# A change to a kernel

A Trainium2 kernel in raw Bass for eight cores. Each change is traced through the code before it is run; then its result is given, and at the end why.

## The inputs

From the reference program:

~~~python
D_MODEL = 1024
BATCH = 8
SEQ = 2048
DEPTH = 1
EPS = 1e-6
MLA_HEADS = 8
MLA_NOPE = 64
MLA_ROPE = 32
MLA_VDIM = 64
MLA_Q_RANK = 384
MLA_KV_RANK = 256
MLA_QK = MLA_NOPE + MLA_ROPE
MLA_WIDTH = MLA_HEADS * MLA_VDIM
ROPE_THETA = 10000.0
Q_BLOCK = 128
GLA_HEADS = 4
GLA_DK = D_MODEL // 2
GLA_DV = D_MODEL
GLA_HK = GLA_DK // GLA_HEADS
GLA_HV = GLA_DV // GLA_HEADS
GLA_GATE_RANK = 16
GLA_GATE_NORM = 16.0
GLA_CHUNK = 64
SPLITS = (MLA_Q_RANK, MLA_KV_RANK, MLA_ROPE, MLA_WIDTH,
          GLA_DK, GLA_DK, GLA_DV, GLA_GATE_RANK, GLA_DV,
          D_MODEL, D_MODEL)
D_IN = sum(SPLITS)
def setup_inputs(seed: int = 0) -> dict:
    key = jax.random.key(seed)
    ks = jax.random.split(key, 20)
    def w(k, shape, fan_in):
        return jax.random.normal(k, shape, jnp.float32) * fan_in ** -0.5
    def gain(k, shape):
        return 1.0 + 0.02 * jax.random.normal(k, shape, jnp.float32)
    x = jax.random.normal(ks[0], (BATCH, SEQ, D_MODEL), jnp.float32)
    positions = (jnp.arange(SEQ, dtype=jnp.int32)[None, :]
                 + jax.random.randint(ks[1], (BATCH, 1), 0, 64, dtype=jnp.int32))
    return {
        'x': x,
        'positions': positions,
        'g_in': gain(ks[2], (DEPTH, D_MODEL)),
        'w_in': w(ks[3], (DEPTH, D_MODEL, D_IN), D_MODEL),
        'g_q': gain(ks[4], (DEPTH, MLA_Q_RANK)),
        'w_uq': w(ks[5], (DEPTH, MLA_Q_RANK, MLA_HEADS * MLA_QK), MLA_Q_RANK),
        'g_kv': gain(ks[6], (DEPTH, MLA_KV_RANK)),
        'w_ukv': w(ks[7], (DEPTH, MLA_KV_RANK, MLA_HEADS * (MLA_NOPE + MLA_VDIM)), MLA_KV_RANK),
        'w_gla_gate': w(ks[8], (DEPTH, GLA_GATE_RANK, GLA_DK), GLA_GATE_RANK),
        'b_gla_gate': 0.01 * jax.random.normal(ks[9], (DEPTH, GLA_DK), jnp.float32),
        'g_gla': gain(ks[10], (DEPTH, GLA_HV)),
        'w_proj_mla': w(ks[11], (DEPTH, MLA_WIDTH, D_MODEL), MLA_WIDTH),
        'w_proj_gla': w(ks[12], (DEPTH, GLA_DV, D_MODEL), GLA_DV),
        'w_out': w(ks[13], (DEPTH, D_MODEL, D_MODEL), D_MODEL),
        'g_final': gain(ks[14], (D_MODEL,)),
    }
~~~

## The kernel

This version passes the check below. Parts that the changes do not touch are left out, as marked.

~~~python
import math
import numpy as np
import concourse.bass as bass
import concourse.mybir as mybir
from concourse.bass_utils import run_bass_kernel_spmd
F32 = mybir.dt.float32
BF16 = mybir.dt.bfloat16
I32 = mybir.dt.int32
AF = mybir.ActivationFunctionType
ALU = mybir.AluOpType
DSZ = {F32: 4, BF16: 2, I32: 4}
S = 2048
D = 1024
NT = 16
NC4 = 4
EPS = 1e-6
DIN = 6320
C_CQ, C_CKV, C_KR, C_ZM, C_QG, C_KG, C_VG, C_ALR, C_ZG, C_GM, C_GG = (
    0, 384, 640, 672, 1184, 1696, 2208, 3232, 3248, 4272, 5296)
NXB = 4
NPT = 3
UNITS = 40
SCALE = 96.0 ** -0.5
TWO_PI = 2 * math.pi
C1 = 6.28125
C2 = TWO_PI - C1
class Arena:
    def __init__(self, nc, nbytes):
        self.t = nc.alloc_sbuf_tensor("arena", [128, nbytes // 4], F32)
        self.nbytes = nbytes
        self.top = 0
        self.views = {F32: self.t}
    def at(self, off, dtype, n):
        sz = DSZ[dtype]
        assert off % 4 == 0 and off + n * sz <= self.nbytes, ("SBUF arena overflow", off, n * sz, self.nbytes)
        if dtype not in self.views:
            self.views[dtype] = self.t.bitcast(dtype)
        return self.views[dtype][:, off // sz: off // sz + n]
    def tile(self, dtype, n, align=64):
        off = (self.top + align - 1) // align * align
        self.top = off + n * DSZ[dtype]
        return self.at(off, dtype, n)
class Banks:
    def __init__(self, nc):
        self.full = [nc.alloc_semaphore(f"bank{b}_full") for b in range(8)]
        self.drained = [nc.alloc_semaphore(f"bank{b}_drained") for b in range(8)]
        self.n_full = [0] * 8
        self.n_drained = [0] * 8
        self.of = {}
    def take(self, key, b, drains=1, fills=1):
        before = self.n_drained[b]
        self.n_full[b] += fills
        self.n_drained[b] += drains
        self.of[key] = (b, self.n_full[b], before, self.n_drained[b])
class Engine:
    def __init__(self, e):
        self.e = e
        self.seen = {}
    def wait_ge(self, sem, value):
        if value > self.seen.get(sem.name, 0):
            self.seen[sem.name] = value
            self.e.wait_ge(sem, value)
def r3(ap, a):
    return ap.rearrange("p (a b) -> p a b", a=a)
def k3(dram2d):
    return dram2d.rearrange("(kc p) n -> p kc n", p=128)
PIECES = {"lat": 8, "sm": 8, "X1": 3, "X2": 3, "q": 3, "k": 2, "v": 4, "qg": 8, "kg": 8}
def group(key):
    n = PIECES[key[0]]
    return [("F", key, k) for k in range(n)]
def order_front():
    def quarters(c):
        q0 = group(("lat", c, 0)) + group(("lat", c, 1)) + [("ones", c, 0)]
        if c > 0:
            q0 += group(("k", 0, c - 1)) + group(("v", 0, c - 1))
        q0 += group(("lat", c, 2))
        q1 = [("ones", c, 1)] + group(("sm", c)) + [("ones", c, 2)] + group(("lat", c, 3))
        q2 = group(("lat", c, 4)) + [("ones", c, 3)]
        q3 = [("ones", c, 4)]
        if c < 3:
            q2 += group(("X1", c)) + group(("X2", c))
            q3 += group(("q", 0, c))
        return [q0, q1, q2, q3]
    out = [("rtr", 0, 0), ("rtr", 0, 1), ("xs", 0), ("xs", 1)]
    for t in range(NT):
# ... lines 86 to 93 left out
    for part in quarters(3):
        out += part
    return out
def attention_units():
    return [(p, c, hh, k) for p in range(4) for c in range(NC4) for hh in range(2) for k in range(2 * c + 2)]
N_QKG = (6, 7, 7, 12)
def order_attention():
    units = attention_units()
    qkg = [(w, l, c) for c in range(NC4) for l in range(4) for w in ("qg", "kg")]
    out = []
    fill, done, cost, total = [], 0, 0.0, 1.0
    def weight(u):
        p, c, hh, k = units[u]
        return 0.6 + 0.6 if k == 2 * c + 1 else 1.0
    for u in range(len(units) + 2):
        if u < len(units):
            if u % UNITS == 0:
# ... lines 111 to 119 left out
                groups += mine
                out += fill[done:]
                fill, done, cost = [f for g in groups for f in group(g)], 0, 0.0
                total = sum(weight(v) for v in range(u, u + UNITS))
            out.append(("S", u))
        if u >= 2:
            out.append(("PV", u - 2))
        if u < len(units):
            cost += weight(u)
            until = min(len(fill), int(math.ceil(len(fill) * cost / total)))
            out += fill[done:until]
            done = until
    return out
def order_gates():
    chains = [(c, l) for c in range(NC4) for l in range(4)]
    out = []
    for i in range(2 * NT):
        out.append(("vg", i // 2, i % 2))
        if i % 2 == 0:
            j = i // 2
            out += [("gate",) + chains[j], ("gexp",) + chains[j], ("gln",) + chains[j], ("scan",) + chains[j]]
            if j > 0:
                out += [("gexps",) + chains[j - 1], ("gmul",) + chains[j - 1]]
    out += [("gexps",) + chains[-1], ("gmul",) + chains[-1]]
    return out
def order_gla():
    zg = [("zg", m, c) for c in range(NC4) for m in range(8)]
# ... lines 147 to 150 left out
    for i in range(2 * NT + 3):
# ... lines 152 to 160 left out
        if 0 <= i - 3 < 2 * NT:
            out.append(("st2b", i - 3))
    return out + groups[done:]
def order_merge():
    return [(which, m, c) for which in ("ym", "yg") for m in range(8) for c in range(NC4)]
def build_program():
    nc = bass.Bass("TRN2", target_bir_lowering=False)
    def din(name, shape, dt=F32):
        return nc.dram_tensor(name, shape, dt, kind="ExternalInput").ap()
    x_d = din("x", [S, D])
    pos_d = din("pos", [128, NT], I32)
    gin_d = din("g_in", [1, D])
    win_d = din("w_in", [D, DIN])
    wsm_d = din("w_small", [D, 128])
    gq_d = din("g_q", [128, 3])
    wuq_d = din("w_uq", [384, 768])
    gkv_d = din("g_kv", [128, 2])
    wukv_d = din("w_ukv", [256, 1024])
    wgg_d = din("w_gla_gate", [16, 512])
    bgg_d = din("b_gla_gate", [128, 4])
    ggla_d = din("g_gla", [128, 2])
    wpm_d = din("w_proj_mla", [512, D])
    wpg_d = din("w_proj_gla", [D, D])
    wout_d = din("w_out", [D, D])
    gfin_d = din("g_final", [1, D])
    out_d = nc.dram_tensor("out", [S, D], F32, kind="ExternalOutput").ap()
    A = Arena(nc, 212736)
    psum = nc.alloc_psum_tensor("psum", [128, 4096], F32)
    psum_b = psum.bitcast(BF16)
    B = Banks(nc)
    def bank(i):
        return psum[:, i * 512:(i + 1) * 512]
    def bank2(i):
        return r3(psum[:, i * 512:(i + 2) * 512], 2)
    def bank_b(i):
        return psum_b[:, i * 1024:(i + 1) * 1024]
    hT = r3(A.tile(BF16, 8 * S), 8)
    slots = [A.tile(BF16, 4096) for _ in range(4)]
    off_oT = (A.top + 63) // 64 * 64
    oT = r3(A.tile(BF16, 4 * S), 4)
    junk = A.tile(BF16, D)
    ident_b = A.tile(BF16, 128)
    ident_f = A.tile(F32, 128)
    ones_b = A.tile(BF16, 128)
    maskb = A.tile(BF16, 128)
    mask01 = A.tile(BF16, 128)
    eps_t = A.tile(F32, 1)
    mhalf = A.tile(F32, 2)
    lnq_t = A.tile(F32, 1)
    sign_t = A.tile(F32, 1)
    gq_t = A.tile(F32, 3)
    gkv_t = A.tile(F32, 2)
    ggl_t = A.tile(F32, 2)
    nbg_t = A.tile(F32, 4)
    dec = r3(A.tile(F32, 4 * NT), 4)
    posi = A.tile(I32, NT)
    posf = A.tile(F32, NT)
    freqrow = A.tile(F32, 16)
    st0 = A.tile(F32, 3 * NT)
    ss4 = [A.tile(F32, 6) for _ in range(2)]
    iota_i = junk.bitcast(I32)[:, 0:128]
    base = (A.top + 63) // 64 * 64
    o_Q, o_V, o_PT, o_rc, o_K = 0, 16384, 28672, 34816, 38912
    o_cq, o_ckv, o_QR, o_wuq, o_wukv, o_qg, o_kg, o_end = 55296, 67584, 75776, 83968, 88576, 92672, 109056, 125440
    assert base + o_end <= A.nbytes, (base + o_end, A.nbytes)
    def at(off, dtype, n):
        return A.at(base + off, dtype, n)
    Qall = r3(at(o_Q, BF16, 4 * S), 4)
    alr = at(o_Q, F32, S)[96:128, :]
    wga = at(o_Q + 8192, F32, 512)[96:128, :]
    V = [r3(at(o_V + 6144 * i, BF16, NT * 192), NT) for i in range(2)]
    PT = [r3(at(o_PT + 2048 * i, BF16, 1024), 2) for i in range(NPT)]
    rc = [at(o_rc + 2048 * i, F32, 512) for i in range(2)]
    Kall = r3(at(o_K, BF16, 4 * S), 4)
    cqT = r3(at(o_cq, BF16, 3 * S), 3)
    ckvT = r3(at(o_ckv, BF16, 2 * S), 2)
    QR = [at(o_QR + 4096 * i, BF16, S) for i in range(2)]
    wuq = r3(at(o_wuq, BF16, 3 * 768), 3)
    wukv = r3(at(o_wukv, BF16, 2 * 1024), 2)
# ... lines 240 to 249 left out
    krt = [slots[i].bitcast(F32)[:, 1536:2048] for i in range(2)]
    xs = [at(o_qg + 4096 * i, F32, D) for i in range(NXB)]
    xn = [at(o_kg + 2048 * i, BF16, D) for i in range(2)]
    gin_bc = at(o_kg + 4096, F32, D)
    ropet = [at(o_kg + 8192 + 2048 * i, F32, 512) for i in range(4)]
    gA = [at(o_K + 2048 * i, F32, 512) for i in range(2)]
    gB = [at(o_K + 4096 + 2048 * i, F32, 512) for i in range(2)]
    gC = [at(o_K + 8192 + 2048 * i, F32, 512) for i in range(2)]
    rmask = at(o_K + 12288, F32, 512)
    kstt = [r3(at(o_K + 14336 + 512 * i, BF16, 256), 2) for i in range(2)]
    junk2 = [at(o_K + 15360 + 512 * i, BF16, 256) for i in range(2)]
    zu = [at(o_K + 1024 * i, BF16, 512) for i in range(3)]
    vg = r3(at(o_cq, BF16, NT * 1024), NT)
    Sbf = [[r3(at(o_wukv + 2048 * p + 1024 * i, BF16, 512), 2) for i in range(2)] for p in range(2)]
    zgT = r3(at(0, BF16, 8 * S), 8)
    Sst = [r3(at(32768 + 2048 * p, F32, 512), 2) for p in range(2)]
    AmT = [r3(at(36864 + 512 * i, BF16, 256), 2) for i in range(2)]
    kstT = [r3(at(37888 + 512 * i, BF16, 256), 2) for i in range(2)]
    ogn = [junk[:, 512 * i:512 * (i + 1)] for i in range(2)]
    mT = r3(at(o_qg, BF16, 8 * S), 8)
    woutb = r3(at(o_K, BF16, 8 * D), 8)
    yt = [at(32768 + 2048 * i, F32, 512) for i in range(2)]
    yu = [at(36864 + 1024 * i, BF16, 512) for i in range(2)]
    xf = [at(o_cq + 4096 * i, F32, D) for i in range(NXB)]
    oout = [at(o_cq + 16384 + 4096 * i, F32, D) for i in range(2)]
    gfin_bc = at(o_cq + 24576, F32, D)
    slots.append(at(o_cq + 28672, BF16, 4096))
    fst = st0
    UN = attention_units()
    FRONT, ATTN, GATES, GLA, MERGE = order_front(), order_attention(), order_gates(), order_gla(), order_merge()
    NU = len(UN)
    def unit_n0(u):
        p, c, hh, k = UN[u]
        return 256 if k == 2 * c + 1 else 0
    def block_of(u):
        p, c, hh, k = UN[u]
        return (p * NC4 + c) * 2 + hh
    def block_ends(u):
        p, c, hh, k = UN[u]
        return k == 2 * c + 1
    n_lat = n_misc = 0
    for st in FRONT + ATTN:
        if st[0] == "xt":
            B.take(st, 2 + st[1] % 2)
        elif st[0] == "rtr":
            B.take(st, n_misc % 2)
            n_misc += 1
        elif st[0] == "ones" and st[2] in (2, 4):
            B.take(st, 7)
        elif st[0] == "F" and st[2] == 0:
            if st[1][0] in ("lat", "sm"):
                B.take(st[1], 4 + n_lat % 3)
                n_lat += 1
            else:
                B.take(st[1], n_misc % 2)
                n_misc += 1
        elif st[0] == "S":
            B.take(st, 2 + 2 * (st[1] % 2))
        elif st[0] == "PV" and block_ends(st[1]):
            n = block_of(st[1])
            B.take(("O", n), 6 + n % 2, fills=0)
    evac = {}
    for st in GATES:
        if st[0] == "vg":
            B.take(st, len(evac) % 3)
            evac[st] = ("dve", "act")[len(evac) % 2]
        elif st[0] == "gate":
            B.take(st, 3 + (st[1] * 4 + st[2]) % 4)
    n_z = 0
    for st in GLA:
# ... lines 320 to 322 left out
        elif st[0] == "st0":
            B.take(("A", st[1]), 0)
            if st[1] // 2 < NT - 1:
                B.take(("kt", st[1]), 2)
        elif st[0] == "st1":
            B.take(("o", st[1]), 3 + st[1] % 2)
            if st[1] // 2 < NT - 1:
                B.take(("ps", st[1]), 5)
        elif st[0] == "st2b":
            B.take(("ot", st[1]), 6)
    for n, st in enumerate(MERGE):
        B.take(("y",) + st, (n % 2) * 2)
        B.take(("g",) + st, (n % 2) * 2 + 1)
    for t in range(NT):
        for hf in range(2):
            B.take(("f", t, hf), 4 + hf + 2 * (t % 2))
    sem = nc.alloc_semaphore
    d_cq = [sem(f"d_cq{j}") for j in range(3)]
    d_ckv, d_sm = sem("d_ckv"), sem("d_sm")
    d_slot = [sem(f"d_slot{i}") for i in range(5)]
    d_wuq, d_wukv = sem("d_wuq"), sem("d_wukv")
    n_loads = [0] * 5
    W = {}
    def load(name, slot, dram, c0, ncols, kcn, after):
        n_loads[slot] += 1
        W[name] = (slot, n_loads[slot], r3(slots[slot][:, 0:kcn * ncols], kcn), k3(dram)[:, :, c0:c0 + ncols], after)
    load("qg", 2, win_d, C_QG, 512, 8, None)
    load("kg", 3, win_d, C_KG, 512, 8, None)
    load("vg0", 0, win_d, C_VG, 512, 8, ("lat", 3, 2))
    load("vg1", 1, win_d, C_VG + 512, 512, 8, ("lat", 3, 4))
    load("zg0", 2, win_d, C_ZG, 512, 8, ("qg", 3, 3))
    load("zg1", 3, win_d, C_ZG + 512, 512, 8, ("kg", 3, 3))
    load("zm", 0, win_d, C_ZM, 512, 8, ("vg", NT - 1, 0))
    load("wpm", 1, wpm_d, 0, 1024, 4, ("vg", NT - 1, 1))
    load("gm0", 2, win_d, C_GM, 512, 8, ("zg", 3, 3))
    load("gm1", 3, win_d, C_GM + 512, 512, 8, ("zg", 7, 3))
    load("pg0", 4, wpg_d, 0, 512, 8, None)
    load("gg0", 0, win_d, C_GG, 512, 8, ("zm", 3, 3))
    load("pg1", 1, wpg_d, 512, 512, 8, ("y", "ym", 7, 3))
    load("gg1", 2, win_d, C_GG + 512, 512, 8, ("g", "ym", 3, 3))
    wcq = r3(slots[0][:, 0:8 * 384], 8)
    wckv = r3(slots[1][:, 0:2048], 8)
    wsm = r3(slots[1][:, 2048:3072], 8)
    g_const, v_const, g_vones, g_gcon = sem("g_const"), sem("v_const"), sem("g_vones"), sem("g_gcon")
    d_xs = [sem(f"d_xs{i}") for i in range(NXB)]
    d_gin, d_pos, d_small = sem("d_gin"), sem("d_pos"), sem("d_small")
    a_xss, a_xln, a_xrs, v_xn = sem("a_xss"), sem("a_xln"), sem("a_xrs"), sem("v_xn")
    v_ang, a_sin = sem("v_ang"), sem("a_sin")
    a_sq, p_ones, a_lln, a_lrs = sem("a_sq"), sem("p_ones"), sem("a_lln"), sem("a_lrs")
    g_w, g_lq, v_lkv = sem("g_w"), sem("g_lq"), sem("v_lkv")
    v_kr1, v_kr, g_qr = sem("v_kr1"), sem("v_kr"), sem("g_qr")
    d_k0 = [sem(f"d_k0_{c}") for c in range(NC4)]
    d_q0 = [sem(f"d_q0_{c}") for c in range(NC4)]
    d_k1 = sem("d_k1")
    d_q = [None] + [sem(f"d_q{p}") for p in range(1, 4)]
    p_pv, a_rln, a_rc = sem("p_pv"), sem("a_rln"), sem("a_rc")
    d_wga, d_gla = sem("d_wga"), sem("d_gla")
    a_gexp, a_gln, v_scan, a_dec, a_gB, a_gC = (
        sem("a_gexp"), sem("a_gln"), sem("v_scan"), sem("a_dec"), sem("a_gB"), sem("a_gC"))
    v_qmul, v_kmul = sem("v_qmul"), sem("v_kmul")
    v_kst, a_sbf, a_oss, g_oms, g_ors = sem("v_kst"), sem("a_sbf"), sem("a_oss"), sem("g_oms"), sem("g_ors")
    v_zm, g_wg, v_yu, v_mT = sem("v_zm"), sem("g_wg"), sem("v_yu"), sem("v_mT")
    d_gfin = sem("d_gfin")
    d_wout = [sem("d_wout0"), sem("d_wout1")]
    d_xf = [sem(f"d_xf{i}") for i in range(NXB)]
    a_fss, a_fln, a_frs, v_oo = sem("a_fss"), sem("a_fln"), sem("a_frs"), sem("v_oo")
    d_out = [sem("d_out0"), sem("d_out1")]
    def full(key):
        b, n, _, _ = B.of[key]
        return B.full[b], n
    def drained(key):
        b, _, _, after = B.of[key]
        return B.drained[b], after
    LAST_O = [("O", 30), ("O", 31)]
    LAST_OT = ("ot", 2 * NT - 1)
    def sp_program(engine):
        e = Engine(engine)
        def load_x(t):
            engine.dma_start(out=xs[t % NXB], in_=x_d[t * 128:(t + 1) * 128, :]).then_inc(d_xs[t % NXB], 16)
        engine.dma_start(out=posi, in_=pos_d).then_inc(d_pos, 16)
        load_x(0)
        engine.dma_start(out=gin_bc, in_=gin_d.to_broadcast([128, D])).then_inc(d_gin, 16)
        for t in range(1, NXB):
            load_x(t)
        engine.dma_start(out=gq_t, in_=gq_d).then_inc(d_small, 16)
        engine.dma_start(out=gkv_t, in_=gkv_d).then_inc(d_small, 16)
# ... lines 409 to 411 left out
        for c in range(NC4):
            sl = slice(c * 512, (c + 1) * 512)
            e.wait_ge(v_kr, c + 1)
            for hf in range(2):
                engine.dma_start(out=Kall[64 + 16 * hf:80 + 16 * hf, 0:2, sl], in_=krope[32 * hf:32 * hf + 16, sl].unsqueeze(1).to_broadcast([16, 2, 512])).then_inc(d_k0[c], 16)
            if c < 3:
                e.wait_ge(g_qr, 2 * c + 2)
                for h in range(2):
                    for hf in range(2):
                        engine.dma_start(out=Qall[64 + 16 * hf:80 + 16 * hf, h, sl], in_=QR[hf][16 * h:16 * h + 16, sl]).then_inc(d_q0[c], 16)
        e.wait_ge(*full(("rtr", 3, 0)))
        e.wait_ge(*full(("rtr", 3, 1)))
        for hf in range(2):
            engine.dma_start(out=Kall[64 + 16 * hf:80 + 16 * hf, 2:4, :], in_=krope[32 * hf:32 * hf + 16, :].unsqueeze(1).to_broadcast([16, 2, S])).then_inc(d_k1, 16)
        e.wait_ge(g_qr, 8)
        sl = slice(3 * 512, 4 * 512)
        for h in range(2):
            for hf in range(2):
                engine.dma_start(out=Qall[64 + 16 * hf:80 + 16 * hf, h, sl], in_=QR[hf][16 * h:16 * h + 16, sl]).then_inc(d_q0[3], 16)
        e.wait_ge(g_gcon, 1)
        engine.dma_start(out=wga[16:32, :], in_=wgg_d).then_inc(d_wga, 16)
        engine.dma_start(out=nbg_t, in_=bgg_d).then_inc(d_gla, 16)
        engine.dma_start(out=ggl_t, in_=ggla_d).then_inc(d_gla, 16)
        for p in range(1, 4):
            if p >= 2:
                e.wait_ge(p_pv, UNITS * (p - 1))
            for h in range(2 * p, 2 * p + 2):
                for hf in range(2):
                    engine.dma_start(out=Qall[64 + 16 * hf:80 + 16 * hf, h % 4, :], in_=QR[hf][16 * h:16 * h + 16, :]).then_inc(d_q[p], 16)
        e.wait_ge(*drained(LAST_OT))
        engine.dma_start(out=gfin_bc, in_=gfin_d.to_broadcast([128, D])).then_inc(d_gfin, 16)
# ... lines 443 to 452 left out
    def pool_program(engine):
        e = Engine(engine)
        TT = engine.tensor_tensor
        def load_slot(name):
            slot, _, dst, src, after = W[name]
            if after is not None:
                e.wait_ge(*full(after))
            engine.dma_start(out=dst, in_=src).then_inc(d_slot[slot], 16)
        engine.iota(iota_i, [[1, 128]], base=0, channel_multiplier=-1).then_inc(g_const, 1)
        for j in range(16):
            fj = float(np.float32(10000.0) ** np.float32(-j / 16.0))
            engine.memset(freqrow[:, j:j + 1], fj).then_inc(g_const, 1)
        for j in range(3):
            engine.dma_start(out=wcq[:, :, j * 128:(j + 1) * 128], in_=k3(win_d)[:, :, C_CQ + j * 128:C_CQ + (j + 1) * 128]).then_inc(d_cq[j], 16)
        engine.dma_start(out=wsm, in_=k3(wsm_d)).then_inc(d_sm, 16)
        engine.memset(eps_t, EPS).then_inc(g_const, 1)
        engine.memset(ones_b, 1.0).then_inc(g_const, 1)
        engine.memset(mhalf, -0.5).then_inc(g_const, 1)
        engine.memset(lnq_t, math.log(128.0 ** -0.5)).then_inc(g_const, 1)
        engine.memset(sign_t, 1.0).then_inc(g_const, 1)
        e.wait_ge(g_const, 22)
        engine.memset(sign_t[0:16, :], -1.0).then_inc(g_const, 1)
        engine.dma_start(out=wckv, in_=k3(win_d)[:, :, C_CKV:C_CKV + 256]).then_inc(d_ckv, 16)
        engine.memset(V[0][:, :, 64:128], 1.0).then_inc(g_vones, 1)
        def rotate(c):
            sl = slice(c * 512, (c + 1) * 512)
            e.wait_ge(*drained(("X1", c)))
            e.wait_ge(*drained(("X2", c)))
            TT(out=QR[0][:, sl], in0=ropet[0], in1=ropet[1], op=ALU.subtract).then_inc(g_qr, 1)
            TT(out=QR[1][:, sl], in0=ropet[2], in1=ropet[3], op=ALU.add).then_inc(g_qr, 1)
# ... lines 483 to 487 left out
            elif st == ("ones", 0, 1):
                e.wait_ge(d_small, 32)
                e.wait_ge(d_wuq, 16)
                TT(out=wuq, in0=wuq, in1=gq_t.unsqueeze(2).to_broadcast([128, 3, 768]), op=ALU.mult).then_inc(g_w, 1)
                e.wait_ge(d_wukv, 16)
                TT(out=wukv, in0=wukv, in1=gkv_t.unsqueeze(2).to_broadcast([128, 2, 1024]), op=ALU.mult).then_inc(g_w, 1)
            elif st == ("xt", 12):
                e.wait_ge(v_xn, 12)
                load_slot("qg")
                load_slot("kg")
            elif st[0] == "ones" and st[2] == 2:
                _, c, _ = st
                e.wait_ge(a_lrs, 2 * c + 1)
                for j in range(3):
                    e.wait_ge(*drained(("lat", c, j)))
                    sl = cqT[:, j, c * 512:(c + 1) * 512]
                    TT(out=sl, in0=sl, in1=rtmp[1], op=ALU.mult).then_inc(g_lq, 1)
            elif st[0] == "F" and st[1][0] == "X2" and st[2] == 2:
                rotate(st[1][1])
        e.wait_ge(v_kr, 4)
        e.wait_ge(*full(("ones", 3, 4)))
        e.wait_ge(v_lkv, 8)
        e.wait_ge(g_lq, 12)
        engine.memset(V[1][:, :, 64:128], 1.0).then_inc(g_vones, 1)
        load_slot("vg0")
        load_slot("vg1")
        e.wait_ge(*full(("rtr", 3, 0)))
        e.wait_ge(*full(("rtr", 3, 1)))
        e.wait_ge(g_vones, 2)
        engine.memset(wga, 0.0).then_inc(g_gcon, 1)
        e.wait_ge(g_gcon, 1)
        rotate(3)
        e.wait_ge(d_gla, 32)
        engine.tensor_scalar(out=nbg_t, in0=nbg_t, scalar1=-1.0, scalar2=None, op0=ALU.mult).then_inc(g_gcon, 1)
        load_slot("zg0")
        load_slot("zg1")
        e.wait_ge(p_pv, NU)
        engine.memset(rmask, 1.0).then_inc(g_gcon, 1)
        e.wait_ge(g_gcon, 3)
        engine.memset(r3(rmask, 4)[:, :, 0:1], 0.0).then_inc(g_gcon, 1)
        load_slot("zm")
        load_slot("wpm")
        for u in range(2 * NT):
            ss = ss4[u % 2]
            if u == 28:
                load_slot("gm0")
            e.wait_ge(a_oss, 2 * u + 2)
            engine.tensor_scalar(out=ss[:, 2:4], in0=ss[:, 0:2], scalar1=1.0 / 256, scalar2=EPS, op0=ALU.mult, op1=ALU.add).then_inc(g_oms, 1)
            e.wait_ge(g_oms, u + 1)
            TT(out=ss[:, 4:6], in0=ss[:, 2:4], in1=mhalf[:, 0:2], op=ALU.pow).then_inc(g_ors, 1)
        load_slot("gm1")
        e.wait_ge(*drained(LAST_OT))
        load_slot("pg0")
        load_slot("gg0")
        def gains(name):
            slot, n, w, _, _ = W[name]
            e.wait_ge(d_slot[slot], 16 * n)
            for par in range(2):
                half = w.rearrange("p (k two) n -> p k two n", two=2)[:, :, par, :]
                engine.tensor_scalar(out=half, in0=half, scalar1=ggl_t[:, par:par + 1], scalar2=None, op0=ALU.mult).then_inc(g_wg, 1)
        gains("pg0")
        e.wait_ge(v_zm, 16)
        for hf in range(2):
            engine.dma_start(out=woutb[:, :, hf * 512:(hf + 1) * 512], in_=k3(wout_d)[:, :, hf * 512:(hf + 1) * 512]).then_inc(d_wout[hf], 16)
        load_slot("gg1")
        load_slot("pg1")
        gains("pg1")
    def pe_program(engine):
        e = Engine(engine)
        def bank_free(key):
            b, _, before, _ = B.of[key]
            e.wait_ge(B.drained[b], before)
            return b
        def evacuated(key):
            e.wait_ge(*drained(key))
        def weights(name):
            slot, n, w, _, _ = W[name]
            e.wait_ge(d_slot[slot], 16 * n)
            return w
        def last_of(key, mm):
            mm.then_inc(full(key)[0], 1)
        def hT_ready(c):
            for t in range(4 * c, 4 * c + 4):
                evacuated(("xt", t))
# ... lines 572 to 624 left out
        for st in FRONT:
            if st[0] == "rtr":
                _, g, idx = st
                e.wait_ge(v_const, 2)
                e.wait_ge(a_sin, idx + 1)
                b = bank_free(st)
# ... lines 631 to 634 left out
            elif st[0] == "xt":
# ... lines 636 to 638 left out
                for kc in range(8):
                    mm = engine.transpose(out=bank_b(b)[:, kc * 128:(kc + 1) * 128], in_=xn[t % 2][:, kc * 128:(kc + 1) * 128], identity=ident_b)
                last_of(st, mm)
            elif st[0] == "F":
                piece(st[1], st[2])
            elif st[0] == "ones":
                _, c, j = st
                fin = ("ones", c, 2 if j < 3 else 4)
                b = B.of[fin][0]
                e.wait_ge(g_const, 23)
                e.wait_ge(a_sq, 5 * c + j + 1)
                if j in (0, 3):
                    bank_free(fin)
                mm = engine.matmul(bank(b), lhsT=ones_b, rhs=sq[n_ones % 4], start=(j in (0, 3)), stop=(j in (2, 4)))
                n_ones += 1
                mm.then_inc(B.full[b] if j in (2, 4) else p_ones, 1)
        for st in ATTN:
            if st[0] == "S":
                u = st[1]
                p, c, hh, k2 = UN[u]
                i = (2 * p + hh) % 4
                b = bank_free(st)
                if u < 2:
                    evacuated(("xt", NT - 1))
                    for cc, j in ((3, 2), (3, 3), (3, 4)):
                        evacuated(("lat", cc, j))
                    evacuated(("sm", 3))
                evacuated(("q", p, c))
                if p == 0:
                    e.wait_ge(d_q0[c], 64)
                else:
                    e.wait_ge(d_q[p], 64)
                for m in range(2):
                    kt = 2 * k2 + m
                    j = kt - 4 * c
                    n0 = 128 * j if j > 0 else 0
                    evacuated(("k", p, kt // 4))
                    if p == 0:
                        e.wait_ge(d_k0[kt // 4], 32)
                    else:
                        e.wait_ge(d_k1, 32)
                    mm = engine.matmul(bank(b + m)[:, n0:512], lhsT=Kall[0:96, i, kt * 128:(kt + 1) * 128], rhs=Qall[0:96, i, c * 512 + n0:(c + 1) * 512], start=True, stop=(j < 0))
                    if j >= 0:
                        mm = engine.matmul(bank(b + m)[:, n0:n0 + 128], lhsT=ident_b, rhs=maskb, start=False, stop=True)
                last_of(st, mm)
            elif st[0] == "PV":
                u = st[1]
                p, c, hh, k2 = UN[u]
                n = block_of(u)
                evacuated(("S", u))
                e.wait_ge(g_vones, 1 if p % 2 == 0 else 2)
                b = B.of["O", n][0]
                if k2 == 0:
                    bank_free(("O", n))
                for m in range(2):
                    kt = 2 * k2 + m
                    j = kt - 4 * c
                    n0 = 128 * j if j > 0 else 0
                    evacuated(("v", p, kt // 4))
                    mm = engine.matmul(bank(b)[:, n0:512], lhsT=V[p % 2][:, kt, 64 * hh:64 * hh + 128], rhs=PT[u % NPT][:, m, n0:512], start=(kt == 0), stop=(kt == 4 * c + 3))
                mm.then_inc(p_pv, 1)
            else:
                piece(st[1], st[2])
        for st in GATES:
            if st[0] == "vg":
                _, t, hp = st
                w = weights(("vg0", "vg1")[hp])
                b = bank_free(st)
                for kc in range(8):
                    mm = engine.matmul(bank(b), lhsT=hT[:, kc, t * 128:(t + 1) * 128], rhs=w[:, kc, :], start=(kc == 0), stop=(kc == 7))
                last_of(st, mm)
            elif st[0] == "gate":
                _, c, l = st
                e.wait_ge(d_wga, 16)
                evacuated(("sm", c))
                b = bank_free(st)
                last_of(st, engine.matmul(bank(b), lhsT=wga[:, l * 128:(l + 1) * 128], rhs=alr[:, c * 512:(c + 1) * 512], start=True, stop=True))
        for st in GLA:
            if st[0] in ("zg", "zm"):
                _, m, c = st
                w = weights("zm" if st[0] == "zm" else ("zg0", "zg1")[m // 4])
                b = bank_free(st)
                for kc in range(8):
                    mm = engine.matmul(bank(b), lhsT=w[:, kc, (m % 4) * 128:(m % 4 + 1) * 128], rhs=hT[:, kc, c * 512:(c + 1) * 512], start=(kc == 0), stop=(kc == 7))
                last_of(st, mm)
            elif st[0] == "st0":
# ... lines 725 to 730 left out
                for l in range(2):
                    mm = engine.matmul(bank(b)[:, l * 128:(l + 1) * 128], lhsT=kgT[:, 2 * p + l, tb], rhs=qgT[:, 2 * p + l, tb], start=True, stop=True)
                last_of(("A", u), mm)
                if t < NT - 1:
                    e.wait_ge(v_kst, u + 1)
                    b = bank_free(("kt", u))
                    for l in range(2):
                        mm = engine.transpose(out=bank_b(b)[:, l * 128:(l + 1) * 128], in_=kstT[u % 2][:, l, :], identity=ident_b)
                    last_of(("kt", u), mm)
            elif st[0] == "st1":
                u = st[1]
# ... lines 742 to 748 left out
                for l in range(2):
                    o_ap = bank(b)[:, l * 256:(l + 1) * 256]
                    h = 2 * p + l
                    mm = engine.matmul(o_ap, lhsT=AmT[u % 2][:, l, :], rhs=vg[:, t, h * 256:(h + 1) * 256], start=True, stop=(t == 0))
                    if t > 0:
                        mm = engine.matmul(o_ap, lhsT=qgT[:, h, tb], rhs=Sbf[p][t % 2][:, l, :], start=False, stop=True)
                last_of(("o", u), mm)
                if t < NT - 1:
                    evacuated(("kt", u))
                    b = bank_free(("ps", u))
                    for l in range(2):
                        h = 2 * p + l
                        mm = engine.matmul(bank(b)[:, l * 256:(l + 1) * 256], lhsT=kstt[u % 2][:, l, :], rhs=vg[:, t, h * 256:(h + 1) * 256], start=True, stop=True)
                    last_of(("ps", u), mm)
            elif st[0] == "st2b":
# ... lines 764 to 766 left out
                for kc in range(4):
                    mm = engine.transpose(out=bank_b(b)[:, kc * 128:(kc + 1) * 128], in_=ogn[u % 2][:, kc * 128:(kc + 1) * 128], identity=ident_b)
                last_of(("ot", u), mm)
        for st in MERGE:
# ... lines 771 to 776 left out
                e.wait_ge(v_zm, 16)
                for kc in range(4):
                    mm = engine.matmul(bank(b), lhsT=w[:, kc, m * 128:(m + 1) * 128], rhs=oT[:, kc, sl], start=(kc == 0), stop=(kc == 3))
            else:
                w = weights(("pg0", "pg1")[m // 4])
                e.wait_ge(g_wg, 2 * (m // 4) + 2)
                evacuated(LAST_OT)
                for kc in range(8):
                    mm = engine.matmul(bank(b), lhsT=w[:, kc, cols], rhs=zgT[:, kc, sl], start=(kc == 0), stop=(kc == 7))
            last_of(("y",) + st, mm)
            wg = weights((("gm0", "gm1") if which == "ym" else ("gg0", "gg1"))[m // 4])
            b = bank_free(("g",) + st)
            for kc in range(8):
                mm = engine.matmul(bank(b), lhsT=wg[:, kc, cols], rhs=hT[:, kc, sl], start=(kc == 0), stop=(kc == 7))
            last_of(("g",) + st, mm)
        for t in range(NT):
            e.wait_ge(v_mT, 28 + t // 4 + 1)
            for hf in range(2):
                e.wait_ge(d_wout[hf], 16)
                b = bank_free(("f", t, hf))
                for kc in range(8):
                    mm = engine.matmul(bank(b), lhsT=mT[:, kc, t * 128:(t + 1) * 128], rhs=woutb[:, kc, hf * 512:(hf + 1) * 512], start=(kc == 0), stop=(kc == 7))
                last_of(("f", t, hf), mm)
    def act_program(engine):
        e = Engine(engine)
        def filled(key):
            e.wait_ge(*full(key))
            return B.of[key][0]
        def evacuated(key):
            e.wait_ge(*drained(key))
        e.wait_ge(v_ang, 11)
        for idx in range(2):
            src = r3(ang[1][:, idx * 256:(idx + 1) * 256], NT).unsqueeze(2).to_broadcast([128, NT, 8, 16])
            engine.activation(out=rep[idx].rearrange("p (t h f) -> p t h f", t=NT, h=8), in_=src, func=AF.Sin).then_inc(a_sin, 1)
        e.wait_ge(v_const, 4)
        e.wait_ge(g_const, 23)
        n_sq = 0
        for st in FRONT:
            if st[0] == "xs":
                t = st[1]
                ss, ln, rs = (st0[:, 3 * t + k:3 * t + k + 1] for k in range(3))
                e.wait_ge(d_xs[t % NXB], 16 * (t // NXB + 1))
                engine.activation(out=junk, in_=xs[t % NXB], func=AF.Square, accum_out=ss).then_inc(a_xss, 1)
                e.wait_ge(a_xss, t + 1)
                engine.activation(out=ln, in_=ss, func=AF.Ln, scale=1.0 / D, bias=eps_t).then_inc(a_xln, 1)
                e.wait_ge(a_xln, t + 1)
                engine.activation(out=rs, in_=ln, func=AF.Exp, scale=-0.5).then_inc(a_xrs, 1)
            elif st[0] == "xc":
                t = st[1]
                b = filled(("xt", t))
                engine.activation(out=hT[:, :, t * 128:(t + 1) * 128], in_=r3(bank_b(b), 8), func=AF.Copy).then_inc(B.drained[b], 1)
            elif st[0] == "F" and st[1][0] == "lat" and st[2] == 7:
                _, c, j = st[1]
                b = filled(st[1])
                if n_sq >= 4:
                    cc, jj = divmod(n_sq - 4, 5)
                    if jj in (2, 4):
                        e.wait_ge(*full(("ones", cc, jj)))
                    else:
                        e.wait_ge(p_ones, 3 * cc + (0, 1, 1, 2, 2)[jj] + 1)
                engine.activation(out=sq[n_sq % 4], in_=bank(b), func=AF.Square).then_inc(a_sq, 1)
                n_sq += 1
                if j >= 3:
                    engine.activation(out=ckvT[:, j - 3, c * 512:(c + 1) * 512], in_=bank(b), func=AF.Copy).then_inc(B.drained[b], 1)
            elif st[0] == "ones" and st[2] in (2, 4):
                _, c, j = st
                b = filled(st)
                i = 0 if j == 2 else 2
                engine.activation(out=rtmp[i], in_=bank(b), func=AF.Ln, scale=1.0 / (384.0 if j == 2 else 256.0), bias=eps_t).then_inc(B.drained[b], 1)
# ... lines 846 to 850 left out
        for st in ATTN:
            if st[0] == "S":
                u = st[1]
                n0 = unit_n0(u)
                b = filled(st)
                if u >= NPT:
                    e.wait_ge(p_pv, u - NPT + 1)
                elif u == 0:
                    e.wait_ge(v_lkv, 8)
                    e.wait_ge(g_lq, 12)
                engine.activation(out=PT[u % NPT][:, :, n0:512], in_=bank2(b)[:, :, n0:512], func=AF.Exp, scale=SCALE).then_inc(B.drained[b], 1)
            elif st[0] == "PV" and block_ends(st[1]):
                u = st[1]
                b = B.of["O", n_o][0]
                slo = 64 if UN[u][2] == 0 else 0
                k = n_o % 2
                if n_o == 0:
# ... lines 868 to 877 left out
        e.wait_ge(p_pv, NU)
        e.wait_ge(g_gcon, 2)
        for st in GATES:
            if st[0] == "vg" and evac[st] == "act":
# ... lines 882 to 908 left out
        for st in GLA:
# ... lines 910 to 919 left out
            elif st[0] == "st0":
                u = st[1]
                if u // 2 < NT - 1:
                    b = filled(("kt", u))
                    if u >= 2:
                        filled(("ps", u - 2))
# ... lines 926 to 941 left out
        evacuated(LAST_OT)
        for n, st in enumerate(MERGE):
            b = filled(("g",) + st)
            engine.activation(out=yt[n % 2], in_=bank(b), func=AF.Tanh, scale=0.5).then_inc(B.drained[b], 1)
# ... lines 946 to 954 left out
    def dve_program(engine):
        e = Engine(engine)
        def filled(key):
            e.wait_ge(*full(key))
            return B.of[key][0]
        def evacuated(key):
            e.wait_ge(*drained(key))
        TT, TS, STT, CP = engine.tensor_tensor, engine.tensor_scalar, engine.scalar_tensor_tensor, engine.tensor_copy
        e.wait_ge(g_const, 17)
        e.wait_ge(d_pos, 16)
        CP(out=posf, in_=posi).then_inc(v_ang, 1)
        e.wait_ge(v_ang, 1)
        TT(out=r3(ang[0][:, 0:256], NT), in0=posf.unsqueeze(2).to_broadcast([128, NT, 16]), in1=freqrow.unsqueeze(1).to_broadcast([128, NT, 16]), op=ALU.mult).then_inc(v_ang, 1)
        e.wait_ge(v_ang, 2)
        TS(out=ang[0][:, 256:512], in0=ang[0][:, 0:256], scalar1=math.pi / 2, scalar2=None, op0=ALU.add).then_inc(v_ang, 1)
        e.wait_ge(v_ang, 3)
        TS(out=ang_i[2], in0=ang[0], scalar1=1.0 / TWO_PI, scalar2=None, op0=ALU.mult).then_inc(v_ang, 1)
        e.wait_ge(v_ang, 4)
        CP(out=ang[3], in_=ang_i[2]).then_inc(v_ang, 1)
        e.wait_ge(v_ang, 5)
        STT(out=ang[1], in0=ang[3], scalar=-C1, in1=ang[0], op0=ALU.mult, op1=ALU.add).then_inc(v_ang, 1)
        e.wait_ge(v_ang, 6)
        STT(out=ang[0], in0=ang[3], scalar=-C2, in1=ang[1], op0=ALU.mult, op1=ALU.add).then_inc(v_ang, 1)
        e.wait_ge(v_ang, 7)
        TS(out=ang[2], in0=ang[0], scalar1=math.pi, scalar2=-TWO_PI, op0=ALU.is_gt, op1=ALU.mult)
        TS(out=ang[3], in0=ang[0], scalar1=-math.pi, scalar2=TWO_PI, op0=ALU.is_lt, op1=ALU.mult).then_inc(v_ang, 1)
        e.wait_ge(v_ang, 8)
        TT(out=ang[1], in0=ang[0], in1=ang[2], op=ALU.add).then_inc(v_ang, 1)
        e.wait_ge(v_ang, 9)
        TT(out=ang[0], in0=ang[1], in1=ang[3], op=ALU.add).then_inc(v_ang, 1)
        e.wait_ge(v_ang, 10)
        TS(out=ang[1], in0=ang[0], scalar1=math.pi, scalar2=-math.pi, op0=ALU.min, op1=ALU.max).then_inc(v_ang, 1)
        TS(out=ident_f, in0=iota_i, scalar1=0, scalar2=None, op0=ALU.is_equal).then_inc(v_const, 1)
        e.wait_ge(v_const, 1)
        CP(out=ident_b, in_=ident_f).then_inc(v_const, 1)
        TS(out=maskb, in0=iota_i, scalar1=0, scalar2=-30000.0, op0=ALU.is_lt, op1=ALU.mult).then_inc(v_const, 1)
        TS(out=mask01, in0=iota_i, scalar1=0, scalar2=None, op0=ALU.is_ge).then_inc(v_const, 1)
        def piece_done(key):
            kind = key[0]
            if kind == "X2":
                c = key[1]
                sl = slice(c * 512, (c + 1) * 512)
                if c > 0:
                    e.wait_ge(g_qr, 2 * c)
                b = filled(("X1", c))
                TT(out=ropet[0], in0=bank(b), in1=cosT[:, sl], op=ALU.mult)
                TT(out=ropet[3], in0=bank(b), in1=sinT[:, sl], op=ALU.mult).then_inc(B.drained[b], 1)
                b = filled(("X2", c))
                TT(out=ropet[1], in0=bank(b), in1=sinT[:, sl], op=ALU.mult)
                TT(out=ropet[2], in0=bank(b), in1=cosT[:, sl], op=ALU.mult).then_inc(B.drained[b], 1)
            elif kind in ("q", "k"):
                _, p, c = key
                sl = slice(c * 512, (c + 1) * 512)
                if p >= 2:
                    e.wait_ge(p_pv, UNITS * (p - 1))
                dst = Qall if kind == "q" else Kall
                i = 2 * (p % 2)
                b = filled(key)
                CP(out=dst[0:64, i, sl], in_=bank(b)[0:64, :])
                CP(out=dst[0:64, i + 1, sl], in_=bank(b)[64:128, :]).then_inc(B.drained[b], 1)
            elif kind == "v":
                _, p, c = key
                e.wait_ge(g_vones, 1 + p % 2)
                if p >= 2:
                    e.wait_ge(p_pv, UNITS * (p - 1))
                b = filled(key)
                dst = V[p % 2][:, 4 * c:4 * c + 4, :].rearrange("p t (s e) -> p t s e", s=3)[:, :, 0:3:2, :]
                CP(out=dst, in_=bank(b).rearrange("p (t s e) -> p t s e", t=4, s=2)).then_inc(B.drained[b], 1)
            elif kind in ("qg", "kg"):
                _, l, c = key
                b = filled(key)
                if kind == "kg":
                    e.wait_ge(g_qr, 8)
                dst = qgT if kind == "qg" else kgT
                CP(out=dst[:, l, c * 512:(c + 1) * 512], in_=bank(b)).then_inc(B.drained[b], 1)
# ... lines 1030 to 1074 left out
        for st in ATTN:
            if st[0] == "PV" and block_ends(st[1]):
                p, c, hh, k2 = UN[st[1]]
                vlo, slo = (0, 64) if hh == 0 else (64, 0)
                b = B.of["O", n_o][0]
                e.wait_ge(a_rc, n_o + 1)
                TT(out=oT[vlo:vlo + 64, p, c * 512:(c + 1) * 512], in0=bank(b)[vlo:vlo + 64, :], in1=rc[n_o % 2][slo:slo + 64, :], op=ALU.mult).then_inc(B.drained[b], 1)
                n_o += 1
            elif st[0] == "F" and st[2] == PIECES[st[1][0]] - 1:
                piece_done(st[1])
        e.wait_ge(g_gcon, 4)
        for st in GATES:
            if st[0] == "vg" and evac[st] == "dve":
# ... lines 1088 to 1106 left out
        for st in GLA:
# ... lines 1108 to 1113 left out
            elif st[0] == "st0":
# ... lines 1115 to 1117 left out
                if t < NT - 1:
                    e.wait_ge(a_dec, 4 * (t // 4) + 2 * p + 2)
                    e.wait_ge(v_kmul, 4 * (t // 4) + 2 * p + 2)
                    if u >= 2:
                        filled(("kt", u - 2))
                    TT(out=kstT[u % 2], in0=kgT[:, 2 * p:2 * p + 2, tb], in1=dec[:, 2 * p:2 * p + 2, t:t + 1].to_broadcast([128, 2, 128]), op=ALU.mult).then_inc(v_kst, 1)
                b = filled(("A", u))
# ... lines 1125 to 1149 left out
            elif st[0] == "st2b":
# ... lines 1151 to 1157 left out
                TT(out=zsl, in0=r3(bank_b(b)[:, 0:512], 4), in1=zsl, op=ALU.mult).then_inc(B.drained[b], 1)
        for n, st in enumerate(MERGE):
            which, m, c = st
            sl = slice(c * 512, (c + 1) * 512)
# ... lines 1162 to 1184 left out
    with nc.Block() as block:
# ... lines 1186 to 1189 left out
        block.sync(sp_program)
    return nc
_NC_CACHE = {}
def kernel(x, positions, g_in, w_in, g_q, w_uq, g_kv, w_ukv, w_gla_gate, b_gla_gate,
# ... lines 1194 to 1227 left out
    _NC_CACHE["last"] = res
    return np.stack([np.asarray(r["out"], dtype=np.float32) for r in res.results], axis=0)
~~~

## The check

Each version is built for the chip and then run in the instruction-level simulator with its race detector on. The run must end, and the outputs must be finite and agree with the reference within bounds. A version can fail by a data race, a semaphore race, a deadlock, NaN or inf, wrong values, a read of memory that it has not written, or a refusal by the build. The simulator fills memory that was never written with NaN and refuses most reads of bytes that still belong to an earlier tile. The race detector takes semaphore waits and drains, with what follows from them, as order. Queue order serves between TensorE's matmuls and transposes, except in the row-tile case below; on another engine it does not order a compute instruction's write after an earlier compute instruction's read, whatever the distance. It also counts as data races, when nothing orders them, two engines on one PSUM bank and 32-partition quadrant, reads included; two matmuls from different row tiles of one tiling mode into one bank and quadrant; and two Pool instructions in which different Q7 cores both read or both write the same 16 partitions, the cores being counted from each operand's start partition. A wait on an engine's compute instruction covers its earlier compute instructions. Most reads of SBUF or PSUM bytes last written under another tensor's name are refused, padding included.

## Change 1, to the kernel above

~~~diff
--- before.py
+++ after.py
@@ -202,7 +202,6 @@
     ident_b = A.tile(BF16, 128)
     ident_f = A.tile(F32, 128)
     ones_b = A.tile(BF16, 128)
-    maskb = A.tile(BF16, 128)
     mask01 = A.tile(BF16, 128)
     eps_t = A.tile(F32, 1)
     mhalf = A.tile(F32, 2)
@@ -281,6 +280,8 @@
     def unit_n0(u):
         p, c, hh, k = UN[u]
         return 256 if k == 2 * c + 1 else 0
+    def n_diag(u):
+        return sum(1 for p, c, hh, k in UN[:u + 1] if k >= 2 * c)
     def block_of(u):
         p, c, hh, k = UN[u]
         return (p * NC4 + c) * 2 + hh
@@ -363,7 +364,7 @@
     wcq = r3(slots[0][:, 0:8 * 384], 8)
     wckv = r3(slots[1][:, 0:2048], 8)
     wsm = r3(slots[1][:, 2048:3072], 8)
-    g_const, v_const, g_vones, g_gcon = sem("g_const"), sem("v_const"), sem("g_vones"), sem("g_gcon")
+    g_const, v_const, g_vones, g_gcon, g_sel = sem("g_const"), sem("v_const"), sem("g_vones"), sem("g_gcon"), sem("g_sel")
     d_xs = [sem(f"d_xs{i}") for i in range(NXB)]
     d_gin, d_pos, d_small = sem("d_gin"), sem("d_pos"), sem("d_small")
     a_xss, a_xln, a_xrs, v_xn = sem("a_xss"), sem("a_xln"), sem("a_xrs"), sem("v_xn")
@@ -519,6 +520,13 @@
         rotate(3)
         e.wait_ge(d_gla, 32)
         engine.tensor_scalar(out=nbg_t, in0=nbg_t, scalar1=-1.0, scalar2=None, op0=ALU.mult).then_inc(g_gcon, 1)
+        for u, (p, c, hh, k2) in enumerate(UN):
+            if k2 >= 2 * c:
+                e.wait_ge(*drained(("S", u)))
+                for m in range(2):
+                    n0 = 128 * (2 * k2 + m - 4 * c)
+                    blk = PT[u % NPT][:, m, n0:n0 + 128]
+                    engine.affine_select(out=blk, in_=blk, pattern=[[1, 128]], compare_op=ALU.is_ge, fill=0.0, base=0, channel_multiplier=-1).then_inc(g_sel, 1)
         load_slot("zg0")
         load_slot("zg1")
         e.wait_ge(p_pv, NU)
@@ -677,15 +685,15 @@
                         e.wait_ge(d_k0[kt // 4], 32)
                     else:
                         e.wait_ge(d_k1, 32)
-                    mm = engine.matmul(bank(b + m)[:, n0:512], lhsT=Kall[0:96, i, kt * 128:(kt + 1) * 128], rhs=Qall[0:96, i, c * 512 + n0:(c + 1) * 512], start=True, stop=(j < 0))
-                    if j >= 0:
-                        mm = engine.matmul(bank(b + m)[:, n0:n0 + 128], lhsT=ident_b, rhs=maskb, start=False, stop=True)
+                    mm = engine.matmul(bank(b + m)[:, n0:512], lhsT=Kall[0:96, i, kt * 128:(kt + 1) * 128], rhs=Qall[0:96, i, c * 512 + n0:(c + 1) * 512], start=True, stop=True)
                 last_of(st, mm)
             elif st[0] == "PV":
                 u = st[1]
                 p, c, hh, k2 = UN[u]
                 n = block_of(u)
                 evacuated(("S", u))
+                if n_diag(u) > n_diag(u - 1):
+                    e.wait_ge(g_sel, 2 * n_diag(u))
                 e.wait_ge(g_vones, 1 if p % 2 == 0 else 2)
                 b = B.of["O", n][0]
                 if k2 == 0:
@@ -808,7 +816,7 @@
         for idx in range(2):
             src = r3(ang[1][:, idx * 256:(idx + 1) * 256], NT).unsqueeze(2).to_broadcast([128, NT, 8, 16])
             engine.activation(out=rep[idx].rearrange("p (t h f) -> p t h f", t=NT, h=8), in_=src, func=AF.Sin).then_inc(a_sin, 1)
-        e.wait_ge(v_const, 4)
+        e.wait_ge(v_const, 3)
         e.wait_ge(g_const, 23)
         n_sq = 0
         for st in FRONT:
@@ -987,7 +995,6 @@
         TS(out=ident_f, in0=iota_i, scalar1=0, scalar2=None, op0=ALU.is_equal).then_inc(v_const, 1)
         e.wait_ge(v_const, 1)
         CP(out=ident_b, in_=ident_f).then_inc(v_const, 1)
-        TS(out=maskb, in0=iota_i, scalar1=0, scalar2=-30000.0, op0=ALU.is_lt, op1=ALU.mult).then_inc(v_const, 1)
         TS(out=mask01, in0=iota_i, scalar1=0, scalar2=None, op0=ALU.is_ge).then_inc(v_const, 1)
         def piece_done(key):
             kind = key[0]
~~~

### Trace

1. The hunks in order.
- `maskb = A.tile(BF16, 128)` goes. The arena shrinks by 256 bytes and later offsets slide down.
- `n_diag(u)` counts units up to u with `k >= 2 * c`.
- The semaphore `g_sel` is added.
- Pool gets a loop over `UN`. It waits on `drained(("S", u))`, then issues two `affine_select` in place on `PT[u % NPT]`, each incrementing `g_sel`.
- The PE mask matmul goes, and every S matmul has `stop=True`.
- PE waits `g_sel >= 2 * n_diag(u)` before a diagonal PV.
- ACT waits `v_const` 3 instead of 4, and DVE no longer writes `maskb`.

2. Does any wait still count four increments of `v_const`? DVE now increments at `ident_f` (1), `ident_b` (2) and `mask01` (3). The printed waits are DVE 1, PE 2 (ident_b) and ACT 3. ACT's wait guards `junk`, which aliases `iota_i`; the last reader of `iota_i` is now `mask01`, whose increment is the third. No printed line waits for 4.

3. Space and alignment: the arena gets smaller, and `tile` rounds each offset up to 64. Slices of `base` stay multiples of 4. Nothing overflows.

4. Is the mask the right triangle? The old one was `iota_i < 0` with pattern `[[1,128]]` and multiplier -1, so query j minus key p below 0 received -30000. The select computes j - p with the same numbers, keeps where `is_ge` 0, and writes 0.0 elsewhere. PT has keys on partitions (the lhsT of S is `Kall`) and queries on the free axis. The orientation agrees, and exp of about -30000 times SCALE was 0 as well. The denominator comes from the ones columns of V through the same PT, so it is also masked.

5. Which columns are selected? For c=0, k2=0: m=0 gives n0=0, m=1 gives 128. For k2=1: 256 and 384. For c=3, k2=7, m=1: 128*(14+1-12)=384. PE forms n0 from `j = kt - 4 * c` with the same values, so the select hits exactly the 128 columns where the removed matmul added `maskb`. Exp writes from `unit_n0` (0 or 256) to 512, so each block has been written. Without the mask, exp of above-diagonal scores is an ordinary score times 96^-0.5; the normalized inputs keep it far from overflow, and the value is then replaced by 0.

6. PSUM groups: the S matmul has `start=True` over the same `[n0:512]` and nothing accumulates onto it. The Trainium skill's PSUM page says setting last_mm has no observable effect on the chip, so an always-true stop alters nothing there. The columns exp reads beyond a matmul's output are as before.

7. Is the new operand legal? PT lies in SBUF, bf16, [128,128], and the pattern has 128 elements. The Trainium skill bars Pool from PSUM, and PT is not there. Every select starts at partition 0 over 128 partitions, so core k keeps its own 16 partitions in both selects. The neighbour before, `nbg_t`, also starts at 0; the `wga` memset at partition 96 is closed by `e.wait_ge(g_gcon, 1)` before `rotate(3)`.

8. Ordering on PT. ACT's exp of u increments `B.drained[b]`; Pool waits for that value, so its read and write follow exp. PE waits 2 for u=0, 4 for u=1, then `n_diag(2)`=3, so 6. `n_diag(-1)` slices `UN[:0]` and gives 0. The last unit, 159, gives 64, so 128, equal to the total of 2 per unit. Could ACT overwrite PT while Pool works? Exp of u+3 waits `p_pv >= u + 1`, incremented by PV(u), which came after the `g_sel` wait. That chain closes both write-after-read and write-after-write.

9. Is the wait on `drained(("S", u))` sound as a semaphore? S units alternate banks 2 and 4, all drained by ACT on its ordered queue. Exp of u+2 may increment the same bank before Pool looks, but it is a later increment by the same engine. Earlier drains of bank 4 by other engines belong to FRONT, and PE's `bank_free` puts them before S. `g_sel` has Pool alone as its writer.

10. Can Pool reach its loop before PE first needs `g_sel`? PV(0) is emitted after S0, filler, S1, filler, S2. Pool must first pass `v_kr` 4, `("ones",3,4)`, `v_lkv` 8, `g_lq` 12, `rtr` 3, then `rotate(3)` and `d_gla` 32. PE handles `rtr` only in FRONT, and the other waits up to there are FRONT work. `rotate(3)` waits on drained `("X1",3)` and `("X2",3)`; `order_front` places X1 and X2 only for c < 3, so those two are filler inside ATTN. If either comes after PV(0) on PE's list, PE and Pool wait on each other for ever.

11. Counting filler. The first 40 units weigh 32*1.0 + 8*1.2 = 41.6. The filler expected in pass 0 is X1+X2 (6), q, k and v of (0,3) (3+2+4), head pair 1 (4*(3+2+4)=36) and 6 qg/kg groups (48), in all 99. After u=0: ceil(99/41.6)=3 pieces. After u=1 the cost is 2.2: ceil(5.24)=6. So six pieces precede PV(0), exactly X1 and X2 if they lead the list. The lines filling `groups` are left out. The visible text shows only `groups += mine`, which puts qg/kg after what was there; FRONT's own sequence X1, X2, q would lead with them. This cannot be closed from printed lines, though the numbers allow it.

12. The rest of that chain, if X leads. DVE drains X2 after `g_qr >= 6`, before any PV work. `rotate(3)` makes `g_qr` 8; SP passes `g_qr` 8 and `g_gcon` 1, then issues the `nbg_t` and `ggl_t` loads, making `d_gla` 32. SP waits on no PV before that point. Pool then selects for u=0, and PE goes on.

13. Does delaying `zg0` and `zg1` block anything? These loads now follow the select of u=158 and 159. Their consumers are GLA steps, after ATTN. Pool's select for u=159 needs only exp(159), which needs `p_pv` 157, PV(156). There is no cycle in the middle or at the end. `nbg_t` is negated before the loop, so ACT's `g_gcon` 2 is met.

14. Weighing. Mask values, PT order, counts and operands close. The riskiest new access is Pool's in-place write of PT; `e.wait_ge(g_sel, 2 * n_diag(u))` with `p_pv` closes it. The only open fault is a deadlock at PV(0) through `rotate(3)`, which depends on unseen filler order; the printed arithmetic leaves just enough room. The forecast is a pass, with deadlock as the alternative.

Verdict before the run: it passes the check (chance of passing: 66 in 100).

### Result

The version passed the check. It also gave the right result on a Trainium2 chip.

## Why change 1 passed

A near version deadlocked:

~~~text
DeadlockException: Deadlock detected!
simulate(): machine quiescent with 5 timeline(s) still parked — deadlock:
  Core 0: PE waits for PL, PL waits for PE.
  Core 0: PE is stuck at I-614 (EventSemaphore, just before kernel.py:706): g_sel (Sem132) is 0 and must be >= 2. PL I-8124 (TensorScalarAffineSelect, kernel.py:530) would add 1, but comes 3 instructions after I-8121, where PL is stuck; 127 more instructions would add to it.
  Core 0: PL is stuck at I-8121 (EventSemaphore, just before kernel.py:461): bank0_full (Sem100) is 13 and must be >= 48. PE I-631 (Matmult, kernel.py:615) would add 1, but comes 17 instructions after I-614, where PE is stuck; 109 more instructions would add to it.
[cut]
~~~

From that version to this one:

~~~diff
--- before.py
+++ after.py
@@ -521,5 +521,4 @@
         e.wait_ge(d_gla, 32)
         engine.tensor_scalar(out=nbg_t, in0=nbg_t, scalar1=-1.0, scalar2=None, op0=ALU.mult).then_inc(g_gcon, 1)
-        load_slot("zg0")
         for u, (p, c, hh, k2) in enumerate(UN):
             if k2 >= 2 * c:
@@ -529,4 +528,5 @@
                     blk = PT[u % NPT][:, m, n0:n0 + 128]
                     engine.affine_select(out=blk, in_=blk, pattern=[[1, 128]], compare_op=ALU.is_ge, fill=0.0, base=0, channel_multiplier=-1).then_inc(g_sel, 1)
+        load_slot("zg0")
         load_slot("zg1")
         e.wait_ge(p_pv, NU)
~~~

The easy place to break it was Pool's program order. `load_slot("zg0")` waits on `full(("qg", 3, 3))`. That group is attention filler, so PE fills it only after early PV steps, and each diagonal PV now waits `e.wait_ge(g_sel, 2 * n_diag(u))`. The passing version runs the whole select loop first and calls `load_slot("zg0")` after it.

The near version differs only in calling `load_slot("zg0")` before the loop. In its run Pool is stuck at I-8121 with bank0_full at 13 and 48 needed, while the first select, I-8124, comes 3 instructions later. PE is stuck at I-614 on g_sel >= 2, and its next bank0_full increment, I-631, is 17 instructions further on. I-8121 is the zg0 wait: the message puts it just before kernel.py:461, which by the printed line numbers is the `dma_start` in `load_slot`, and of the loads ahead of the first select only zg0 waits on a group that can use bank 0 (vg0 and vg1 wait on `lat` groups, in banks 4 to 6). The rule comes from the code and the message: on an in-order engine, a wait for later PE work must not precede the increment that PE needs first.

The kernel before the change had that wait in the same place, but PE waited on nothing from Pool's later instructions there. PT reuse stays ordered: exp drained, then select, then `g_sel`, then PV, then `p_pv` before the next exp into that slot.

The trace in hindsight. The forecast was right. Step 8's counts (2, 4, 6, and 64 diagonal units giving 128) recount correctly, and the near run's 1 plus 127 selects agrees. Step 11's 99, 41.6 and six pieces also recount.

Steps 10 to 12 decided it by walking Pool's waits before the loop, but the danger named was `rotate(3)`. Step 13 asked only whether delaying zg0 blocks anything, not what an early zg0 wait would do, so the line that matters was passed over. Steps 10 and 11 rested on left-out filler order. The pass settles that doubt, and the near run already had Pool beyond `rotate(3)`. Step 9 leaned partly on drains in left-out lines.

To carry over. When work that one engine must finish inside another engine's loop is added to an in-order queue, check every wait ahead of it on that queue for counts that the other engine reaches only after that work.
